# A change to a kernel

A Trainium2 kernel in raw Bass. Each change is traced through the code before it is run; then its result is given, and at the end why.

## The inputs

From the reference program:

~~~python
D_MODEL = 1024
BATCH = 1
SEQ = 1024
DEPTH = 1
N_MIXERS = 2
MLSTM_HEADS = 4
MLSTM_DK = 128
MLSTM_DV = D_MODEL // MLSTM_HEADS
MLSTM_CHUNK = 128
QK_WIDTH = MLSTM_HEADS * MLSTM_DK
V_WIDTH = MLSTM_HEADS * MLSTM_DV
N_GATE_COLS = 4 * MLSTM_HEADS
MLSTM_IN_WIDTH = 2 * QK_WIDTH + 2 * V_WIDTH + N_GATE_COLS
FORGET_BIAS = 3.0
POOL_WINDOWS = (2, 4, 8, 16)
POOL_GROUPS = len(POOL_WINDOWS)
POOL_GROUP_WIDTH = D_MODEL // POOL_GROUPS
D_FF = 4 * D_MODEL
PLE_DIM = 256
N_MLSTM_LAYERS = (DEPTH + N_MIXERS - 1) // N_MIXERS
N_POOL_LAYERS = DEPTH // N_MIXERS
EPS = 1e-6
RWKV_HEADS = 8
RWKV_HEAD_DIM = 64
RWKV_WIDTH = RWKV_HEADS * RWKV_HEAD_DIM
DECAY_LORA = 64
ICLR_LORA = 64
GN_EPS = 64e-5
ATT_HEADS = 8
ATT_HEAD_DIM = 64
ATT_WIDTH = ATT_HEADS * ATT_HEAD_DIM
KV_LATENT = 128
IDX_HEADS = 8
IDX_HEAD_DIM = 64
TOPK_MAX = 256
Q_BLOCK = 128
NUM_BUCKETS = 32
MAX_DISTANCE = 128
NORM_EPS = 1e-6
N_SHIFT = 3 * RWKV_WIDTH + DECAY_LORA + ICLR_LORA
N_IN = sum(COL_SIZES)
def setup_inputs(seed=0):
    out = dict(first_inputs(seed))
    for name, value in second_inputs(seed + 1).items():
        if name != "x":
            out[name + "_2"] = value
    return out
def setup_inputs(seed=0):
    import zlib
    import numpy as np
    out = dict(_drawn_inputs(seed))
    spreads = {}
    factors = {'norm_ple': 8.0,
     'ple_gate_b': 8.0,
     'ada_b_2': 5.023,
     'norm_g_2': 4.541,
     'w2_2': 5.173,
     'a0_2': 2.76,
     'k_k_2': 74.681,
     'k_a_2': 3.061,
     'lnx_g_2': 58.431,
     'lnx_b_2': 200.0,
     'kv_norm_g_2': 8.0,
     'w_uk_2': 4.048,
     'rel_bias_2': 23.42}
    for name, (base, spread) in spreads.items():
        noise = np.random.default_rng([zlib.crc32(name.encode()), seed]).standard_normal(out[name].shape)
        drawn = base * np.exp(spread * noise) if base else spread * noise
        out[name] = __import__('jax').numpy.asarray(drawn.astype(out[name].dtype))
    for name, factor in factors.items():
        out[name] = (out[name] * factor).astype(out[name].dtype)
    return out
~~~

## The kernel

This version passes the check below. Parts that the changes do not touch are left out, as marked.

~~~python
import numpy as np
import concourse.bass as bass
from concourse import mybir
from concourse.alu_op_type import AluOpType as ALU
F32 = mybir.dt.float32
F32R = mybir.dt.float32r
ACT = mybir.ActivationFunctionType
AX = mybir.AxisListType.X
P = 128
T = 1024
D = 1024
HALF = 512
KT = D // P
EPS = 1e-6
MH = 4
DV = D // MH
L = 128
NC = T // L
DK_SCALE = 128 ** -0.5
FF_GROUPS = 4
SLOTS = 4
ADA_COLS = 512
# ... lines 23 to 50 left out
QK, HSUM, VT, KTOK, SPARE = 0, 8, 16, 24, 28
# ... lines 52 to 87 left out
class Steps:
    def __init__(self, eng, sem):
        self.eng, self.sem, self.n = eng, sem, 0
    def done(self, ins):
        self.n += 1
        ins.then_inc(self.sem, 1)
# ... lines 94 to 112 left out
        S = new_semaphore(nc)
# ... lines 114 to 120 left out
    def loads(self, sp, weights, units, others=None):
# ... lines 122 to 179 left out
    def drain(self, eng, hf, units, take, credit=2, per_unit=None):
# ... lines 181 to 189 left out
def project(nc, m, name, weights, units, hi, lo, dst):
    st = Stream(nc, m, name)
    with nc.Block() as block:
# ... lines 193 to 205 left out
        def _(dve):
            for hf in range(2):
                dve.sem_inc(st.emptied[hf], 2)
            def take(n, s):
                for hf in range(2):
                    dve.wait_ge(st.products, n * 2 + (hf + 3))
                    to = m.chunk(dst + n, half(hf)) if isinstance(n, int) else m.chunk(dst, half(hf), plus=n)
                    nc.vector.tensor_copy(to, m.ps[:, 2 * s + hf, :]).then_inc(st.emptied[hf], 1)
# ... lines 214 to 218 left out
class Units:
    def __init__(self, nc, m, name, halves):
        S = new_semaphore(nc)
# ... lines 222 to 226 left out
    def load(self, sp, n, weights):
        if n >= SLOTS:
            sp.wait_ge(self.products, self.upto[n - SLOTS])
        sp.dma_start(self.m.raw4[:, n % SLOTS, :], weights).then_inc(self.loaded[n % SLOTS], 16)
    def hi(self, act, n):
        act.wait_ge(self.loaded[n % SLOTS], 16 * (n // SLOTS + 1))
        self.nc.scalar.copy(self.m.hi4[:, n % SLOTS, :], self.m.raw4[:, n % SLOTS, :]).then_inc(self.hi_ready, 1)
    def lo(self, pool, n):
        pool.wait_ge(self.hi_ready, n + 1)
        self.nc.gpsimd.tensor_tensor(self.m.lo4[:, n % SLOTS, :], self.m.raw4[:, n % SLOTS, :],
                                     self.m.hi4[:, n % SLOTS, :].bitcast(F32), ALU.subtract).then_inc(self.lo_ready, 1)
# ... lines 238 to 255 left out
    def half_product(self, pe, n, bank, hf, hi, lo, taken, before, ready=None):
# ... lines 257 to 266 left out
XR, XF, VSLOT = 32, 8, 28
# ... lines 268 to 270 left out
def load_scan_rows(sp, m, d, c, q):
    src = m.d["scan_rows"][q, scan_row(d, c):scan_row(d, c) + MH].rearrange("r t -> (r t)")
    sp.dma_start(m.tmp[:, 2 * q + d, :], src.partition_broadcast(P)).then_inc(m.rows_loaded[q][d], 16)
# ... lines 274 to 278 left out
def scan_decays(nc, m, act, u):
# ... lines 280 to 282 left out
    for h in range(MH):
        a = m.tmp[:, 4 + d, h * L:(h + 1) * L]
        ins = nc.scalar.activation(a, a, ACT.Exp, bias=m.gcols[:, 0, r + h:r + h + 1], scale=-1.0)
    ins.then_inc(m.decay_ready, 1)
def mlstm_front(nc, m):
    S = new_semaphore(nc)
# ... lines 289 to 295 left out
    taken, v_turned, v_copied, k_turned = S("in_bank_taken"), S("v_turned"), S("v_copied"), S("k_turned")
# ... lines 297 to 329 left out
    with nc.Block() as block:
# ... lines 331 to 411 left out
                    nc.tensor.matmul(m.ps[:, 5 + k, :], m.const("ones"), even[:, half(k - 1)], start=True, stop=True
                                     ).then_inc(summed, 1)
# ... lines 414 to 440 left out
        def _(act):
# ... lines 442 to 444 left out
            def square_x(k):
                to = (even, odd)[k] if k < 2 else sq[k % 2]
                if k >= 4:
                    act.wait_ge((even_added, odd_added)[k % 2], k // 2 - 1)
                nc.scalar.activation(to, m.chunk(XR + k), ACT.Square).then_inc(x_squared, 1)
# ... lines 450 to 461 left out
            step = Steps(act, astep)
            for n in range(2, FRONT):
                if n + 2 < FRONT:
                    st.hi(act, n + 2)
                if n == 4:
                    nc.scalar.activation(m.cact[:], m.pars("c"), ACT.Sigmoid).then_inc(sigmoid_ready, 1)
# ... lines 468 to 519 left out
        def _(dve):
            step = Steps(dve, dstep)
# ... lines 522 to 552 left out
            for n in range(1, FRONT):
                if V1 <= n < K1:
                    to = VSLOT + n % 4
                else:
                    to = QK + MH + n - K1 if n < Q1 else QK + n - Q1
# ... lines 558 to 576 left out
                if n == 4:
                    dve.wait_ge(sigmoid_ready, 1)
                    nc.vector.tensor_tensor(m.cact[:], m.cact[:], m.pars("c"), ALU.mult).then_inc(silu_ready, 1)
# ... lines 580 to 603 left out
def mlstm_scan(nc, m):
# ... lines 605 to 616 left out
    S = new_semaphore(nc)
# ... lines 618 to 639 left out
    with nc.Block() as block:
# ... lines 641 to 672 left out
        def _(act):
# ... lines 674 to 678 left out
            for u, (d, c, s) in enumerate(units):
# ... lines 680 to 683 left out
                if s < NC - 1:
                    for h in range(MH):
                        r = scan_row(d, c) + h
                        ins = nc.scalar.mul(wv[d][:, h, :], m.values[:, c, h, :], m.gcols[:, 1, r:r + 1])
                    ins.then_inc(wv_ready, 1)
# ... lines 689 to 738 left out
        def _(dve):
# ... lines 740 to 747 left out
            def normalizers(u):
# ... lines 749 to 758 left out
                if u >= first_half:
                    dve.wait_ge(den_ready, u + 1)
                    dve.wait_ge(first_taken, MH * (units.index((1 - d, c, NC - 1 - s)) + 1))
# ... lines 762 to 766 left out
            def update_states(u, hs):
                d, c, s = units[u]
                r = scan_row(d, c)
                for h in hs:
                    st, upd = states[MH * d + h], state_bank(u, h)
                    dve.wait_ge(state_ready, MH * u + h + 1)
                    if s == 0:
                        ins = nc.vector.tensor_copy(st, upd)
                    else:
                        ins = nc.vector.scalar_tensor_tensor(st, st, m.decay_b[:, r + h:r + h + 1], upd, ALU.mult, ALU.add)
                    ins.then_inc(state_updated, 1)
            probs(0)
            probs(1)
            for u, (d, c, s) in enumerate(units):
# ... lines 781 to 786 left out
                if s < NC - 1:
# ... lines 788 to 790 left out
                if s < NC - 1:
# ... lines 792 to 802 left out
PIECES = KT * (3 * D // ADA_COLS)
ATT_ORDER = [8, 9, 0, 1, 2, 3, 4, 5, 6, 7]
TAIL_HALVES = [2] * (2 * KT) + [1] * (2 * KT + 20)
PHASES, TURNS, PAIRS = 2 * FF_GROUPS, 7, 4
# ... lines 807 to 809 left out
P1, P2, P5, P6, P7, P3, P4 = range(TURNS)
# ... lines 811 to 816 left out
class Mlp:
    def __init__(self, nc, m, x_loaded):
        S = new_semaphore(nc)
# ... lines 820 to 823 left out
        self.x_summed, self.taken = S("mlp_x_summed"), S("mlp_bank_taken")
# ... lines 825 to 834 left out
    def ring_hi(self, s):
        j = s % RING
        return self.m.hi4[:, j, 0:HALF] if j < SLOTS else self.m.rounded(RING_HIGH + j - SLOTS, half(0))
    def ring_lo(self, s):
        j = s % RING
        return self.m.hi4[:, j, HALF:2 * HALF] if j < SLOTS else self.m.rounded(RING_HIGH + j - SLOTS, half(1))
    def ring_raw(self, s):
        j = s % RING
        return self.m.wbuf[:, SLOTS + j, HALF:2 * HALF] if j < SLOTS else self.m.chunk(RING_HIGH + j - SLOTS, half(1))
    def a11(self, o):
        return self.m.raw4[:, o, 0:HALF]
    def a12(self, o):
        return self.m.raw4[:, o, HALF:2 * HALF]
# ... lines 848 to 853 left out
    def weights_raw(self, s):
        _, i, o = where(s)
        if i == P1:
            return self.a11(o)
        if i == P2:
            return self.a12(o)
        if i == P4:
# ... lines 861 to 866 left out
    def c12(self, o):
        return self.m.tmp[:, 2 + o, :]
# ... lines 869 to 872 left out
def taken_before(f):
    return 44 * (f // 2) + 16 * (f % 2)
def sums_made(f, i, o):
    return 16 * f + {P5: 2 * o + 1, P6: 2 * o + 2, P7: 8 + o + 1, P3: 12 + o + 1}[i]
def copies_made(f, i, o):
    return 12 * (f // 2) + {P1: 0, P5: PAIRS, P6: 2 * PAIRS}[i] + o + 1
# ... lines 879 to 886 left out
    hi, lo = {(0, 0): (B11, B21), (1, 0): (T2, OP_HI[0]), (1, 1): (T1, T3), (0, 1): (T4, B22)}[k // 4, hf]
    return quarter(hi, k % 4), quarter(lo, k % 4)
# ... lines 889 to 894 stand in the diff
                                   m.rounded(OX + k).bitcast(F32), ALU.mult, ALU.subtract).then_inc(m.o_lo, 1)
def wait_weights_lo(mlp, eng, s):
    q = s % 2
    eng.wait_ge(mlp.w_lo[q], mlp.w_lo_0[q] + s // 2 + 1)
def wait_operand_used(mlp, eng, f, i, o):
    a = 16 * (f // 2)
    if f == 0:
        need = {P1: o + 1, P2: 3 * o + 7, P5: 3 * o + 6, P6: 3 * o + 7, P3: 3 * o + 6}.get(i)
        if need is not None:
            eng.wait_ge(mlp.x_summed, need)
    else:
        need = {P1: 3 * o + 1, P2: 12 + o + 1, P5: 3 * o + 3, P6: 12 + o + 1, P3: 3 * o + 3}.get(i)
        if need is not None:
            eng.wait_ge(mlp.h_summed, mlp.h_summed_0 + a + need)
def block_one_tail(nc, m):
    S = new_semaphore(nc)
    W0, P0, A0 = KT, 2 * KT, 4 * KT
    NA = 10
    st = m.tail
    J_W, J_P, J_A = 2 * W0, 2 * P0, 2 * P0 + 2 * KT
    LAST = PHASES - 1
    LO_LAST = 6
    x_loaded, taken = [S(f"tail_x_loaded{k}") for k in range(KT)], S("tail_bank_taken")
    mlp = Mlp(nc, m, x_loaded)
    o_hi, o_lo, o_ready = m.o_hi, m.o_lo, S("og_ready")
    h_squared, h_steps, h_rooted, h_normed = S("head_squared"), S("head_steps"), S("head_rooted"), S("head_normed")
    h_turned, h_gated, g_hi = S("head_turned"), S("head_gated"), S("gated_hi")
    g_lo, g_lo_last = S("gated_lo"), S("gated_lo_last")
    mlp.relu, mlp.relu_0 = h_normed, NC
    mlp.squared, mlp.squared_0 = h_squared, NC * MH
    mlp.copied, mlp.copied_0 = o_ready, 2 * KT
    mlp.op_hi, mlp.op_hi_0 = g_hi, 2 * KT
    mlp.op_lo, mlp.op_lo_0 = g_lo_last, 2 * (KT - LO_LAST)
    mlp.w_lo, mlp.w_lo_0 = [mlp.w_lo_even, g_lo], [0, 2 * LO_LAST]
    mlp.h_summed, mlp.h_summed_0 = h_gated, 2 * KT
    mlp.w_hi, mlp.w_hi_0 = o_hi, KT
    mlp.x_made, mlp.x_made_0 = h_rooted, 1
# ... lines 932 to 935 left out
    ada_loaded, ada_added, ada_turned = [S(f"ada_loaded{q}") for q in range(3)], S("ada_added"), S("ada_turned")
    mod_steps = S("mod_steps")
# ... lines 938 to 948 left out
    qabs_products, qabs_emptied = S("qabs_products"), [S(f"qabs_emptied{q}") for q in range(2)]
    R = [m.tmp[:, hf, :] for hf in range(2)]
# ... lines 951 to 958 stand in the diff
    ss = m.gcols[:, 0, 0:NC * MH]
    hot, relb, brow = m.xtra[0:32, 0:NDIST], m.xtra[0:32, NDIST:NDIST + AH], m.xtra[0:AH, HALF:HALF + NDIST]
    ckv_r = [m.tmp[:, 2 + hf, :] for hf in range(2)]
# ... lines 962 to 967 stand in the diff
        if n < P0:
            return m.d["w_out"][n - W0]
        if n < A0:
            return m.d["w_pgate"][(n - P0) % KT]
        return m.d["w_att"][ATT_ORDER[(n - A0) % NA]]
    with nc.Block() as block:
        @block.sync
        def _(sp):
            def ada(i):
# ... lines 977 to 982 stand in the diff
                    sp.wait_ge(res_ready, hf * KT + k + 1)
                    sp.dma_start(m.d["residual"][k][:, half(hf)], m.chunk(TX + k, half(hf))).then_inc(res_stored, 16)
            def after_attention_unit(i):
# ... lines 986 to 992 left out
                elif i == 2:
                    store_residual(0)
                elif i == 8:
                    sp.wait_ge(bias_copied, 1)
                    sp.dma_start(m.d["bias_rows"], brow).then_inc(bias_stored, 16)
                elif i == 10:
# ... lines 999 to 1001 left out
                elif i == 12:
# ... lines 1003 to 1007 left out
                elif i == 11:
                    store_residual(1)
                elif i == 13:
# ... lines 1011 to 1013 left out
            def load_top(f, o):
                if f == 0:
                    sp.wait_ge(st.products, st.upto[P0 - SLOTS + o])
                else:
                    sp.wait_ge(mlp.summed, sums_made(f - 1, P3, o))
                    wait_weights_lo(mlp, sp, PER_PHASE * (f - 1) + PAIRS * P2 + o)
                sp.wait_ge(mlp.top_loaded[o], 16 * (f + 1))
                sp.dma_start(m.raw4[:, o, :], m.d["w_mlp"][KT * f + o]).then_inc(mlp.top_loaded[o], 16)
            def load_low(f, o):
                if f == 0:
                    sp.wait_ge(st.products, J_P)
                else:
                    sp.wait_ge(mlp.summed, sums_made(f - 1, P7, o))
                    wait_weights_lo(mlp, sp, PER_PHASE * (f - 1) + PAIRS * P4 + o)
# ... lines 1028 to 1035 left out
                sp.dma_start(mlp.whole(OP_UP[i]), m.d["mlp_lo"][i]).then_inc(mlp.stored[i], 16)
            def reload_hi(f, i):
                sp.dma_start(mlp.whole(OP_HI[(TURNS * f + i) % 3]), m.d["mlp_hi"][i]).then_inc(mlp.hi_loaded[(TURNS * f + i) % 3], 16)
# ... lines 1039 to 1048 stand in the diff
                        sp.wait_ge(mlp.products, PER_PHASE * f + PAIRS * (i + 1))
                        if f % 2 and f < LAST:
                            reload_lo({P3: P4, P4: P3}.get(i, i))
# ... lines 1052 to 1056 left out
                                load_top(f + 1, o)
                        if f < LAST and i == P3:
                            for o in range(PAIRS):
# ... lines 1060 to 1068 stand in the diff
                st.load(sp, n, source(n))
                if n == W0 + SLOTS - 1:
# ... lines 1071 to 1076 stand in the diff
                    sp.wait_ge(mlp.products, MP)
                    for k in range(2):
                        sp.dma_start(m.chunk(PR + k), m.d["pT"][k]).then_inc(p_loaded, 16)
                        sp.dma_start(m.chunk(PW + k).rearrange("p (n j) -> p n j", n=KT),
                                     m.d["w_ple"].rearrange("n p (k j) -> k p n j", k=2)[k]).then_inc(p_loaded, 16)
                after_attention_unit(n - SLOTS - A0)
# ... lines 1083 to 1086 left out
        def _(pe):
# ... lines 1088 to 1091 left out
            def token_sums(bank, tile):
                return nc.tensor.matmul(m.ps[:, bank, :], m.const("ones"), tile, start=True, stop=True)
            def turn_heads(f):
                for hf in range(2):
                    q = 2 * f + hf
                    pe.wait_ge(h_normed, 4 * hf + 4)
                    if q >= 4:
                        pe.wait_ge(h_gated, q - 3)
                    for c in range(4):
                        last = nc.tensor.transpose(m.ps[:, 4 + q % 4, c * P:(c + 1) * P],
                                                   m.chunk(HS + 4 * hf + c, slice(f * P, (f + 1) * P)), m.const("ident"))
                    last.then_inc(h_turned, 1)
            def gated_ready(hf):
                def wait(k):
                    if k < LO_LAST:
                        pe.wait_ge(g_lo, 2 * k + hf + 1)
# ... lines 1108 to 1119 stand in the diff
                                        start=True, stop=True)
            def block_spread(bank, stat, t, col):
                return nc.tensor.matmul(m.ps[:, bank, t * P:(t + 1) * P], stat[:, col:col + 1].to_broadcast([P, P]),
                                        m.const("ident"), start=True, stop=True)
# ... lines 1124 to 1130 left out
            for n in range(2, W0):
                full(n, OX, ORAW)
                for f in T_AFTER.get(n, ()):
# ... lines 1134 to 1139 stand in the diff
                    if i == P1:
                        if f == 0:
                            pe.wait_ge(taken, J_P - 4 + o + 1)
                        else:
# ... lines 1144 to 1150 stand in the diff
                            pe.wait_ge(mlp.taken, t - 2 * PAIRS + o + 1)
                    elif i in (P5, P6):
                        pe.wait_ge(mlp.taken, t + o + 1)
                    elif i in (P7, P3):
# ... lines 1155 to 1157 left out
                else:
                    if i == P1:
                        pe.wait_ge(mlp.taken, t - PAIRS + o + 1)
                    elif i == P2:
                        pe.wait_ge(mlp.taken, t - 2 * PAIRS + o + 1)
                    else:
                        of = {P5: P2, P6: P1, P7: P6, P3: P5, P4: P7}[i]
                        pe.wait_ge(mlp.taken, t + PAIRS * of + o + 1)
            def wait_operand(f, i, k):
                if is_split(f):
                    pe.wait_ge(mlp.op_lo, mlp.op_lo_0 + PAIRS * split_before(f, i) + k + 1)
                elif k == 0:
                    pe.wait_ge(mlp.hi_loaded[(TURNS * f + i) % 3], 16 * hi_loads(f, i))
                    pe.wait_ge(mlp.stored[i], 32 + 16 * (f // 2))
            def mlp_product(s):
# ... lines 1173 to 1175 left out
                out = mlp.bank2(o) if i in (P2, P5, P3) else mlp.bank1(o)
                for k in range(4):
# ... lines 1178 to 1180 left out
                    first, onto = i in (P1, P2, P5) and k == 0, i not in (P1, P2, P5)
# ... lines 1182 to 1185 left out
            for s in range(MP):
                f, i, o = where(s)
                if s == 3:
                    pe.wait_ge(h_gated, 2 * KT)
# ... lines 1190 to 1199 stand in the diff
                if i == 0:
                    pe.wait_ge(p_lo, 2)
# ... lines 1202 to 1209 left out
            def gate_sums(k):
                h, t = divmod(k, 4)
                pe.wait_ge(x2_added, 2 * KT - 2)
                ins = block_sum(S1[h], t, k)
                if k == KT - 1:
                    ins.then_inc(summed, 1)
            def gate_spread(k):
                if k == 4:
                    pe.wait_ge(inverse, 3)
                if k >= 4:
                    for t in (2 * (k % 2), 2 * (k % 2) + 1):
                        ins = block_spread(7 - (k - 4) // 2, token_stat, t, 4 * ((k - 4) // 2) + t)
                    if k % 2:
                        ins.then_inc(spread, 1)
            def join_sums(hf):
                def issue(k):
# ... lines 1226 to 1228 left out
                    if k < 4:
                        block_sum(S2[hf], k, k)
                        ins = block_sum(S1[hf], k, 4 + k)
                        if k == 3:
                            ins.then_inc(j_summed, 1)
                return issue
            def join_spread(hf):
                def issue(k):
                    if k == 4:
                        pe.wait_ge(j_inverse, hf + 1)
                    if k >= 4:
                        q = k // 2 - 2
                        for t in (2 * (k % 2), 2 * (k % 2) + 1):
                            ins = block_spread(7 - q, join_stat[hf], t, 4 * q + t)
                        if k % 2:
                            ins.then_inc(j_spread, 1)
                return issue
            gate_hooks = {1: gate_sums, 2: gate_spread, KT + 3: join_sums(0), KT + 4: join_spread(0)}
            for i in range(2 * KT):
                hf, u = divmod(i, KT)
                n, j = P0 + i, J_P + i
                if i < 4:
                    pe.wait_ge(mlp.taken, taken_before(PHASES) - PAIRS + i + 1)
# ... lines 1252 to 1258 left out
                elif i >= 6:
                    embedding(i - 2)
            embedding(2 * KT - 2)
            def turn(bank, chunk, hf, done):
                for t in range(4):
                    last = nc.tensor.transpose(m.ps[:, bank, t * P:(t + 1) * P],
                                               m.chunk(chunk, slice(hf * HALF + t * P, hf * HALF + (t + 1) * P)), m.const("ident"))
# ... lines 1266 to 1277 left out
            def after_unit(i):
                hf, u = divmod(i, NA)
                if u == 2:
                    pe.wait_ge(ckv_squared, hf + 1)
                    nc.tensor.matmul(m.ps[:, 4, :], m.const("ones"), ckv_r[hf], start=True, stop=True).then_inc(ckv_summed, 1)
# ... lines 1283 to 1304 left out
        def _(act):
            def make_and_square(j):
                k, hf = divmod(j - J_W, 2)
                x = m.chunk(TX + k, half(hf))
# ... lines 1309 to 1314 stand in the diff
            def weights_hi(s):
                f, i, o = where(s)
                if s >= RING:
                    act.wait_ge(mlp.products, s - RING + 1)
                elif s < SLOTS:
                    act.wait_ge(st.products, st.upto[P0 - SLOTS + s])
                else:
                    act.wait_ge(st.products, J_P)
                if i in (P1, P2):
                    act.wait_ge(mlp.top_loaded[o], 16 * (f + 2))
                elif i == P4:
# ... lines 1326 to 1329 left out
            def operand_hi(t):
# ... lines 1331 to 1338 left out
                elif o == 0 and b:
                    act.wait_ge(st.products, J_P)
                if f == 0:
                    if i in (P1, P2, P3):
                        act.wait_ge(mlp.x_made, mlp.x_made_0 + {P1: 2 * o + 1, P2: 2 * o + 9, P3: 2 * o + 10}[i])
                    else:
                        act.wait_ge(mlp.x_summed, {P5: o + 1, P6: 3 * o + 6, P7: 3 * o + 5, P4: 3 * o + 7}[i])
                elif i in (P1, P2, P3):
                    act.wait_ge(mlp.squared, mlp.squared_0 + a + {P1: 0, P2: 12, P3: 4}[i] + o + 1)
                else:
                    act.wait_ge(mlp.h_summed, mlp.h_summed_0 + a + {P5: 3 * o + 1, P6: 3 * o + 3, P7: 3 * o + 2, P4: 12 + o + 1}[i])
                nc.scalar.copy(mlp.hi(f, i, o), mlp.raw(f, i, o)).then_inc(mlp.op_hi, 1)
            def square_hidden(f, i, o):
                g = f // 2
                if i == P4:
                    act.wait_ge(mlp.taken, taken_before(f) + 12 + o + 1)
                    h = mlp.raw(1, P2, o)
                else:
                    act.wait_ge(mlp.relu, mlp.relu_0 + 12 * g + {P2: 0, P7: 4, P3: 8}[i] + o + 1)
                    h = {P2: mlp.raw(1, P1, o), P7: mlp.c22(o), P3: mlp.c12(o)}[i]
                nc.scalar.activation(h, h, ACT.Square).then_inc(mlp.squared, 1)
            def keep_bank(f, i, o):
                act.wait_ge(mlp.products, PER_PHASE * f + PAIRS * (i + 1) if i == P1 else PER_PHASE * f + PAIRS * i + o + 1)
                if i == P1:
                    if f == 0 and o == 0:
                        act.wait_ge(mlp.stored[P1], 32)
                    to, bank = mlp.raw(1, P1, o), mlp.bank1(o)
                elif i == P5:
                    to, bank = mlp.c22(o), mlp.bank2(o)
                else:
# ... lines 1369 to 1372 left out
                    to, bank = mlp.c12(o), mlp.bank1(o)
                nc.scalar.copy(to, bank).then_inc(mlp.copied, 1)
            def second_input(e):
                k, hf = X2_ORDER[e]
                x = m.chunk(TX + k, half(hf))
                act.wait_ge(mlp.taken, taken_before(LAST) + PAIRS * (P2, P7, P3, P4)[e // 4] + e % 4 + 1)
                if e < 4:
                    act.wait_ge(mlp.products, PER_PHASE * LAST + PAIRS * (P1 + 1))
                elif e < 8:
                    act.wait_ge(mlp.products, PER_PHASE * LAST + PAIRS * (P5 + 1))
                elif e >= 12:
# ... lines 1384 to 1387 left out
                elif e in (2, 3):
                    act.wait_ge(x2_added, e - 1)
                elif e >= 6:
# ... lines 1391 to 1395 left out
            def square_heads(c):
                for h in range(MH):
                    n = c * MH + h
                    if n >= 16:
                        act.wait_ge(h_squared, n - 15)
                    nc.scalar.activation(m.tflat[:, (n % 16) * DV:(n % 16 + 1) * DV], m.chunk(HS + c, slice(h * DV, (h + 1) * DV)),
                                         ACT.Square, accum_out=ss[:, n:n + 1]).then_inc(h_squared, 1)
# ... lines 1403 to 1407 left out
            def rounded_heads(f):
                for hf in range(2):
                    act.wait_ge(h_gated, 2 * f + hf + 1)
# ... lines 1411 to 1413 left out
            for n in range(W0):
# ... lines 1415 to 1425 left out
            output_gates(W0 - 1)
            for f in T_AFTER[W0 - 1]:
                rounded_heads(f)
            for n in range(W0, P0):
                if n + 2 < P0:
                    st.hi(act, n + 2)
                else:
                    weights_hi(n + 2 - P0)
                for hf in range(2):
                    make_and_square(2 * n + hf)
                if n == W0 + 5:
# ... lines 1437 to 1445 left out
            for s in range(MP):
# ... lines 1447 to 1452 left out
                if f % 2 == 0 and i == P2:
                    keep_bank(f, P1, o)
# ... lines 1455 to 1460 left out
                if s:
                    if f % 2 == 0 and i in (P2, P7, P3, P4):
# ... lines 1463 to 1482 left out
            def rounded_input(hf, k):
                act.wait_ge(y_ready, hf * KT + k + 1)
                nc.scalar.activation(m.rounded(AH_T + k, half(hf)), m.chunk(AL_T + k, half(hf)), ACT.Identity,
                                     bias=m.mod[:, k:k + 1]).then_inc(h_hi, 1)
# ... lines 1487 to 1541 left out
        def _(pool):
# ... lines 1543 to 1610 left out
            for i in range(2 * KT):
# ... lines 1612 to 1615 left out
                if i == 0:
                    st.lo(pool, P0 + 2)
                    st.lo(pool, P0 + 3)
                elif i == 1:
                    st.lo(pool, P0 + 4)
                else:
                    st.lo(pool, P0 + i + 3)
# ... lines 1623 to 1630 left out
        def _(dve):
            def rest_of_second_input(r):
# ... lines 1633 to 1635 left out
                dve.wait_ge(mlp.products, PER_PHASE * LAST + PAIRS * ((P2, P7, P3, P4)[r // 4] + 1))
# ... lines 1637 to 1667 left out
            def sum_weights(s):
# ... lines 1669 to 1679 left out
                elif i == P7:
                    nc.vector.tensor_tensor(mlp.ring_raw(s), mlp.a11(o), mlp.a21(o), ALU.subtract).then_inc(mlp.summed, 1)
                elif i == P3:
# ... lines 1683 to 1687 left out
            def take_hidden(s):
                f, i, o = where(s)
                t, g = taken_before(f), f // 2
                dve.wait_ge(mlp.products, s + 1)
                if i == P2:
                    h = mlp.raw(1, P1, o)
                    dve.wait_ge(mlp.copied, mlp.copied_0 + copies_made(f, P1, o))
# ... lines 1695 to 1700 left out
                elif i == P7:
# ... lines 1702 to 1707 left out
                elif i == P3:
# ... lines 1709 to 1713 left out
                elif i == P4:
                    if f == 0 and o == 0:
                        dve.wait_ge(mlp.stored[P2], 32)
                    nc.vector.scalar_tensor_tensor(mlp.raw(1, P2, o), mlp.bank1(o), 0.0, R[0], ALU.max, ALU.mult).then_inc(mlp.taken, 1)
            def take_output(s):
                f, i, o = where(s)
                k, hf = {P1: (o, 0), P2: (o, 0), P5: (o + 4, 1), P6: (o, 1), P7: (o + 4, 1), P3: (o, 1), P4: (o + 4, 0)}[i]
                x = m.chunk(TX + k, half(hf))
                dve.wait_ge(mlp.products, s + 1)
                dve.wait_ge(mlp.taken, taken_before(f) + PAIRS * i + o - 3)
                nc.vector.tensor_tensor(x, mlp.bank2(o) if i in (P2, P5, P3) else mlp.bank1(o), x, ALU.add).then_inc(mlp.taken, 1)
            def sum_hidden(f, o):
                a = 16 * (f // 2)
                b11, t1, t2, t3 = mlp.raw(1, P1, o), mlp.raw(1, P5, o), mlp.raw(1, P6, o), mlp.raw(1, P7, o)
# ... lines 1728 to 1735 left out
            def sum_hidden_last(f, o):
# ... lines 1737 to 1741 left out
                nc.vector.tensor_tensor(mlp.raw(1, P4, o), mlp.raw(1, P2, o), mlp.raw(1, P6, o), ALU.subtract).then_inc(mlp.h_summed, 1)
            def gate_heads(f):
                for hf in range(2):
# ... lines 1745 to 1748 left out
                    nc.vector.scalar_tensor_tensor(o, m.ps[:, 4 + q % 4, :], m.par("head_norm", f), o, ALU.mult, ALU.mult
                                                   ).then_inc(h_gated, 1)
            def rest_of_last_heads(f):
                for hf in range(2):
# ... lines 1753 to 1758 stand in the diff
                for hf in range(2):
                    j = 2 * n + hf
# ... lines 1761 to 1763 left out
                if n == 1:
                    dve.wait_ge(h_squared, NC * MH)
# ... lines 1766 to 1770 left out
                if n in (2, 3):
                    for c in range(4 * n - 8, 4 * n - 4):
                        hc = m.chunk(HS + c).rearrange("p (h v) -> p h v", h=MH)
                        nc.vector.tensor_tensor(hc, hc, ss[:, c * MH:(c + 1) * MH].unsqueeze(2).to_broadcast([P, MH, DV]),
# ... lines 1775 to 1782 stand in the diff
                    j = 2 * n + hf
                    x = m.chunk(TX + k, half(hf))
                    if hf == 0:
                        dve.wait_ge(x_loaded[k], 16)
                    dve.wait_ge(st.products, j + 1)
# ... lines 1788 to 1793 stand in the diff
                if n == P0 - 1:
                    weights_lo(1)
            sum_inputs(KT - 1)
            operand_lo(PAIRS)
            operand_lo(PAIRS + 1)
# ... lines 1799 to 1819 stand in the diff
                    if where(s - 1)[0] % 2 == 0:
                        take_hidden(s - 1)
                    else:
                        take_output(s - 1)
                if s == 4:
                    for hf in range(2):
                        dve.wait_ge(summed, hf + 1)
# ... lines 1827 to 1834 stand in the diff
                    e, q, u = where(s - 2)
                    if e % 2 == 0 and q == P3:
                        sum_hidden(e, u)
                    if e % 2 == 0 and q == P4:
                        sum_hidden_last(e, u)
                if 2 * PAIRS <= s + OP_LO_LEAD < MP:
# ... lines 1841 to 1854 stand in the diff
                if f == LAST and i == P5 and o:
                    rest_of_second_input(o - 1)
# ... lines 1857 to 1860 left out
                if f == LAST and i == P4 and o == 0:
                    rest_of_second_input(7)
                if f == LAST and i == P4 and o >= 2:
# ... lines 1864 to 1897 left out
            def join_variance(hf):
                v2, v1 = join_stat[hf][:, 0:4], join_stat[hf][:, 4:8]
# ... lines 1900 to 1906 stand in the diff
                nc.vector.reciprocal(join_stat[hf], join_stat[hf]).then_inc(j_inverse, 1)
            def joined(hf, k):
# ... lines 1909 to 1912 left out
            def rest_of_joined(hf, k):
                dve.wait_ge(h_hi, hf * KT + k + 1)
                y = m.chunk(AL_T + k, half(hf))
                nc.vector.scalar_tensor_tensor(m.rounded(AL_T + k, half(hf)), y, m.mod[:, k:k + 1],
# ... lines 1917 to 1990 left out
def score_rows(m, b):
    n = P * (b + 1)
    if b == T // P - 1:
# ... lines 1994 to 2010 left out
def select_and_project(nc, m):
    S = new_semaphore(nc)
    st = m.hn
    idx_ready, relu_done, relu_used, masked = S("idx_ready"), S("relu_done"), S("relu_used"), S("idx_masked")
    relus = ([m.tflat[:, q * T:(q + 1) * T] for q in range(4)] + [m.chunk(KW), m.xtra[:, 0:T]]
             + [m.wflat[:, (2 * SLOTS - 2 + q) * 1024:(2 * SLOTS - 1 + q) * 1024] for q in range(2)])
    NR = len(relus)
    index_units = [(b, h) for b in range(2, T // P) for h in range(AH)]
    NI = len(index_units)
    topk_step, marked, selected, taken = S("topk_step"), S("rows_marked"), S("selected"), S("hn_bank_taken")
# ... lines 2021 to 2037 left out
    S1 = m.xtra[:, 0:T + 1]
    lora_w = m.xtra[:, T + 32:T + 32 + 2 * P]
# ... lines 2040 to 2050 left out
    with nc.Block() as block:
# ... lines 2052 to 2093 left out
        def _(pool):
            def mix(n):
# ... lines 2096 to 2098 left out
                nc.gpsimd.tensor_tensor(dst, dst, S1[:, 0:T], ALU.add).then_inc(shifted, 1)
            st.lo(pool, 0)
            st.lo(pool, 1)
            for j in range(HALVES):
# ... lines 2103 to 2132 left out
                if p is not None:
                    pool.wait_ge(e2_ready, p + 1)
                    nc.gpsimd.tensor_tensor(R, R, X, ALU.mult).then_inc(r_ready, 1)
                    nc.gpsimd.tensor_copy(m.pl[:, p, :], X[:, RL - 1:T:RL]).then_inc(ends_ready, 1)
# ... lines 2137 to 2188 left out
        def _(act):
            def drain_mixed(j):
# ... lines 2191 to 2200 left out
                nc.scalar.mul(S1[:, 1 + hf * HALF:1 + (hf + 1) * HALF], m.ps[:, j % 4, :], m.par("mu", unit)).then_inc(taken, 1)
            def drain_plain(j):
# ... lines 2203 to 2206 left out
                nc.scalar.activation(m.tmp[:, i % 2, :], m.ps[:, j % 4, :], HN_FUNCS[HN_ORDER[n]]).then_inc(taken, 1)
                act.wait_ge(taken, j + 1)
                act.dma_start(m.d["hn_out"][HN_ORDER[n], hf], m.tmp[:, i % 2, :]).then_inc(stored[i % 2], 16)
# ... lines 2210 to 2286 left out
        def _(dve):
# ... lines 2288 to 2304 left out
            for i, (b, h) in enumerate(index_units):
                n = P * (b + 1)
                acc, wi = score_rows(m, b), m.wi[:, b, h:h + 1]
                dve.wait_ge(relu_done, i + 1)
                if h == 0:
                    ins = nc.vector.tensor_scalar(acc, relus[i % NR][:, 0:n], wi, None, ALU.mult)
                else:
                    dve.wait_ge(relu_used, i)
                    ins = nc.vector.scalar_tensor_tensor(acc, relus[i % NR][:, 0:n], wi, acc, ALU.mult, ALU.add)
                ins.then_inc(relu_used, 1)
                if h == AH - 1:
                    dve.wait_ge(relu_used, i + 1)
                    nc.vector.tensor_tensor(acc[:, n - P:n], acc[:, n - P:n], m.const("causal"), ALU.add).then_inc(masked, 1)
# ... lines 2318 to 2324 left out
            nc.vector.tensor_scalar(rest_mu, m.pars("mu"), -1.0, 1.0, ALU.mult, ALU.add).then_inc(consts_ready, 1)
            nc.vector.tensor_scalar(rest_ka, m.pars("k_a"), -1.0, 1.0, ALU.mult, ALU.add).then_inc(consts_ready, 1)
# ... lines 2327 to 2347 left out
def sparse_attention(nc, m):
    S = new_semaphore(nc)
# ... lines 2350 to 2367 left out
    PAIRS = N // 2
# ... lines 2369 to 2376 left out
    with nc.Block() as block:
# ... lines 2378 to 2451 left out
        def _(act):
# ... lines 2453 to 2471 left out
            for u, (b, h) in enumerate(units):
# ... lines 2473 to 2475 left out
                nc.scalar.copy(pt[u % 4][:, 0:P * (b + 1)], m.psflat[:, 4 * HALF:4 * HALF + P * (b + 1)]).then_inc(copied, 1)
# ... lines 2477 to 2494 left out
        def _(dve):
            nc.vector.memset(sel0[:, 0:P], 0.0)
            nc.vector.tensor_scalar(sel0[:, P:2 * P], m.const("causal"), -1.0, DROP, ALU.is_lt, ALU.mult).then_inc(sel_ready, 1)
# ... lines 2498 to 2543 left out
def rwkv_scan(nc, m):
    S = new_semaphore(nc)
# ... lines 2546 to 2606 left out
    with nc.Block() as block:
# ... lines 2608 to 2801 left out
        def _(pool):
            nc.gpsimd.memset(st, 0.0).then_inc(zero_state, 1)
            nc.gpsimd.memset(m.xtra[:], 0.0).then_inc(y1_cleared, 1)
# ... lines 2805 to 2962 left out
def finish_outputs(nc, m, out):
    S = new_semaphore(nc)
# ... lines 2965 to 2973 left out
    taken, merged, m_hi, m_lo = S("finish_bank_taken"), S("merged"), S("merged_hi"), S("merged_lo")
# ... lines 2975 to 2984 left out
    def pair_product(pe, j, n, out_chunk, hf, hi, lo, ready=None, tiles=range(4)):
# ... lines 2986 to 3002 left out
    with nc.Block() as block:
# ... lines 3004 to 3028 left out
        def _(pe):
            for n, (p, hf) in enumerate(unit):
                nc.tensor.matmul(m.ps[:, n, :], m.const("head_ones"), rwkv(p, hf), start=True, stop=True).then_inc(meaned, 1)
            for n in range(N):
                pe.wait_ge(squared, n + 1)
                nc.tensor.matmul(m.ps[:, n, :], m.const("head_ones"), gsq[n], start=True, stop=True).then_inc(summed, 1)
# ... lines 3035 to 3049 left out
                    last = nc.tensor.matmul(m.ps[:, 4 + hf, t:t + 1], S1[hf][:, t * P:(t + 1) * P], m.const("ones")[:, 0:1],
                                            start=True, stop=True)
# ... lines 3052 to 3185 left out
        def _(dve):
# ... lines 3187 to 3247 left out
            for i in range(2 * KT):
# ... lines 3249 to 3254 left out
                nc.vector.scalar_tensor_tensor(x, m.ps[:, j % 4, :], m.mod[:, 16 + u:17 + u], x, ALU.mult, ALU.add).then_inc(taken, 1)
# ... lines 3256 to 3305 left out
    m.tmp = sb("tmp", [P, 8, HALF])
    m.xtra = sb("xtra", [P, 3 * HALF])
# ... lines 3308 to 3312 left out
    m.mod, m.gain2, m.cact = sb("mod", [P, 24]), sb("gain2", [P, 8]), sb("cact", [P, 8])
    m.relfar, m.wi = sb("relfar", [P, AH]), sb("wi", [P, 8, AH])
    m.pl = sb("pl", [P, RP, 16])
    m.ps = nc.alloc_psum_tensor("ps", [P, 8, HALF], F32)
# ... lines 3317 to 3326 left out
    m.const = lambda name: m.consts[:, CCOL[name]:CCOL[name] + dict(CONSTS)[name]]
    m.par = lambda name, k: m.params[:, PCOL[name] + k:PCOL[name] + k + 1]
    m.par_at = lambda name, i: m.params[:, bass.ds(i + PCOL[name], 1)]
    m.pars = lambda name: m.params[:, PCOL[name]:PCOL[name] + dict(PARAMS)[name]]
# ... lines 3331 to 3348 left out
    for name, stage in stages:
# ... lines 3350 to 3407 left out
~~~

## The check

Each version is built for the chip and then run in the instruction-level simulator with its race detector on. The run must end, and the outputs must be finite and agree with the reference within bounds. A version can fail by a data race, a semaphore race, a deadlock, NaN or inf, wrong values, a read of memory that it has not written, or a refusal by the build. The simulator fills memory that was never written with NaN and refuses most reads of bytes that still belong to an earlier tile. The race detector takes semaphore waits and drains, with what follows from them, as order. Queue order serves between TensorE's matmuls and transposes, except in the row-tile case below; on another engine it does not order a compute instruction's write after an earlier compute instruction's read, whatever the distance. It also counts as data races, when nothing orders them, two engines on one PSUM bank and 32-partition quadrant, reads included; two matmuls from different row tiles of one tiling mode into one bank and quadrant; and two Pool instructions in which different Q7 cores both read or both write the same 16 partitions, the cores being counted from each operand's start partition. A wait on an engine's compute instruction covers its earlier compute instructions. Most reads of SBUF or PSUM bytes last written under another tensor's name are refused, padding included.

## Change 1, to the kernel above

~~~diff
--- before.py
+++ after.py
@@ -889,6 +889,7 @@
 X2_ORDER = [(o, 0) for o in range(4)] + [(o + 4, 1) for o in range(4)] + [(o, 1) for o in range(4)] + [(o + 4, 0) for o in range(4)]
 X2_REST_ORDER = X2_ORDER[0:8] + X2_ORDER[12:16] + X2_ORDER[8:12]
 OG_EARLY = 2
+ADA_FIRST = 2
 def rest_of_gate_input(nc, m, dve, k):
     dve.wait_ge(m.o_hi, k + 1)
     nc.vector.scalar_tensor_tensor(m.rounded(ORAW + k), m.chunk(ORAW + k), m.par("norm_mix", k),
@@ -951,8 +952,8 @@
     sq = [m.tmp[:, 2 + q, :] for q in range(2)]
     S1 = [m.tmp[:, 4 + hf, :] for hf in range(2)]
     S2 = [m.tmp[:, 6 + hf, :] for hf in range(2)]
-    acc = [m.tmp[:, 6 + q, :] for q in range(2)]
-    stage = [m.xtra[:, q * ADA_COLS:(q + 1) * ADA_COLS] for q in range(3)]
+    acc = [m.tmp[:, 6, :], m.tmp[:, 7, :], m.tmp[:, 2, :], m.xtra[:, 0:HALF], m.xtra[:, HALF:T], m.tmp[:, 6, :]]
+    stage = [m.xtra[:, T:T + ADA_COLS], m.tmp[:, 0, :], m.tmp[:, 1, :]]
     work = [m.xtra[:, q * HALF:(q + 1) * HALF] for q in range(3)]
     g_join = m.gain2
     token_stat, join_stat = m.gcols[:, 1, 0:8], [m.gcols[:, 1, 8 + 8 * hf:16 + 8 * hf] for hf in range(2)]
@@ -962,6 +963,8 @@
     T_AFTER = {4: (0, 1), 5: (2, 3), 6: (4, 5), 7: (6, 7)}
     def ada_piece(i):
         return i % KT, i // KT
+    def ada_pieces(n):
+        return range(4 * (n - ADA_FIRST), 4 * (n - ADA_FIRST) + 4) if ADA_FIRST <= n < ADA_FIRST + PIECES // 4 else range(0)
     def source(n):
         if n < W0:
             return m.d["w_in"][FRONT + n]
@@ -977,6 +980,8 @@
                 k, b = ada_piece(i)
                 if i >= 3:
                     sp.wait_ge(ada_added, i - 2)
+                elif i:
+                    sp.wait_ge(h_squared, NC * MH)
                 sp.dma_start(stage[i % 3], m.d["w_ada"][k][:, b * ADA_COLS:(b + 1) * ADA_COLS]).then_inc(ada_loaded[i % 3], 16)
             def store_residual(hf):
                 for k in range(KT):
@@ -1039,10 +1044,11 @@
             def feed_mlp():
                 for o in range(PAIRS):
                     load_top(0, o)
+                    if o == 0:
+                        for i in ada_pieces(P0 - SLOTS + 1):
+                            ada(i)
                 for o in range(PAIRS):
                     load_low(0, o)
-                for i in range(3):
-                    ada(i)
                 store_operand(0)
                 for f in range(PHASES):
                     for i in range(TURNS if f < LAST else P4):
@@ -1060,9 +1066,6 @@
                                 load_low(f + 1, o)
                         if f == 0 and i + 1 < TURNS:
                             store_operand(i + 1)
-                        for q in ((i,) if i < P4 else (i, i + 1)):
-                            if KT * f + 3 + q < PIECES:
-                                ada(KT * f + 3 + q)
             for sem in m.scan_only:
                 sp.sem_clear(sem)
             for n in range(SLOTS, st.units):
@@ -1071,6 +1074,8 @@
                     sp.wait_ge(st.products, J_W)
                     for k in range(KT):
                         sp.dma_start(m.chunk(TX + k), m.d["xT"][k]).then_inc(x_loaded[k], 16)
+                for i in ada_pieces(n - SLOTS + 1):
+                    ada(i)
                 if n == P0 - 1:
                     feed_mlp()
                 if n == P0 + SLOTS - 1:
@@ -1108,12 +1113,16 @@
                     else:
                         pe.wait_ge(g_lo_last, 2 * (k - LO_LAST) + hf + 1)
                 return wait
-            def ada_columns(c):
-                pe.wait_ge(ada_added, KT * (c + 1))
-                pe.wait_ge(mlp.taken, taken_before(c + 1) - 2 * PAIRS + 1)
-                for t in range(4):
-                    ins = nc.tensor.matmul(m.ps[:, PAIRS, t:t + 1], acc[c % 2][:, t * P:(t + 1) * P], m.const("ones")[:, 0:1],
-                                           start=True, stop=True)
+            def ada_columns(q):
+                pe.wait_ge(ada_added, 3 * KT * (q + 1))
+                if q == 0:
+                    pe.wait_ge(h_gated, 2 * KT)
+                else:
+                    pe.wait_ge(mod_steps, 1)
+                for c in range(3):
+                    for t in range(4):
+                        ins = nc.tensor.matmul(m.ps[:, PAIRS, 4 * c + t:4 * c + t + 1], acc[3 * q + c][:, t * P:(t + 1) * P],
+                                               m.const("ones")[:, 0:1], start=True, stop=True)
                 ins.then_inc(ada_turned, 1)
             def block_sum(tile, t, col):
                 return nc.tensor.matmul(m.ps[:, 6, col:col + 1], tile[:, t * P:(t + 1) * P], m.const("ones")[:, 0:1],
@@ -1134,6 +1143,10 @@
                     turn_heads(f)
             for n in range(W0, P0):
                 full(n, GH_T, GL_T, gated_ready if n == W0 else None)
+                if n == W0:
+                    ada_columns(0)
+                if n == P0 - 2:
+                    ada_columns(1)
             def wait_bank(f, i, o):
                 t = taken_before(f)
                 if f % 2 == 0:
@@ -1144,7 +1157,8 @@
                             pe.wait_ge(mlp.taken, t - PAIRS + o + 1)
                     elif i == P2:
                         if f == 0:
-                            pe.wait_ge(h_gated, 2 * KT)
+                            if o == 0:
+                                pe.wait_ge(mod_steps, 2)
                             if o >= 2:
                                 pe.wait_ge(variance, o - 1)
                         else:
@@ -1190,10 +1204,6 @@
                     for hf in range(2):
                         pe.wait_ge(x_added, 2 * KT - 3 + hf)
                         token_sums(6 + hf, S1[hf]).then_inc(summed, 1)
-                if 1 <= f <= 6 and i == P1 and o == 1:
-                    ada_columns(f - 1)
-                if 1 <= f <= 6 and i == P2 and o == 0:
-                    pe.wait_ge(mod_steps, f)
                 mlp_product(s)
             def embedding(i):
                 hf, u = divmod(i, KT)
@@ -1309,6 +1319,8 @@
                 act.wait_ge(taken, j + 1)
                 to = quarter((B11, T3)[hf], k) if k < 4 else quarter((B21, B22)[hf], k - 4)
                 nc.scalar.mul(m.chunk(*to), x, m.par("norm_mlp", k)).then_inc(mlp.x_made, 1)
+                if j == J_W + 2:
+                    act.wait_ge(ada_turned, 1)
                 if 2 <= k:
                     act.wait_ge(x_added, 2 * k + hf - 3)
                 nc.scalar.activation(sq[hf] if k else S1[hf], x, ACT.Square).then_inc(x_squared, 1)
@@ -1753,6 +1765,21 @@
                     dve.wait_ge(g_hi, 2 * f + hf + 1)
                     nc.vector.tensor_tensor(m.rounded(GL_T + f, half(hf)), m.chunk(GL_T + f, half(hf)),
                                             m.rounded(GH_T + f, half(hf)).bitcast(F32), ALU.subtract).then_inc(g_lo_last, 1)
+            def ada(i):
+                k, c = ada_piece(i)
+                to = acc[c]
+                dve.wait_ge(ada_loaded[i % 3], 16 * (i // 3 + 1))
+                if k == 0:
+                    if c == 5:
+                        dve.wait_ge(ada_turned, 1)
+                    nc.vector.tensor_scalar(to, stage[i % 3], m.cact[:, 0:1], None, ALU.mult).then_inc(ada_added, 1)
+                else:
+                    dve.wait_ge(ada_added, i)
+                    nc.vector.scalar_tensor_tensor(to, stage[i % 3], m.cact[:, k:k + 1], to, ALU.mult, ALU.add).then_inc(ada_added, 1)
+            def mod_columns(q):
+                dve.wait_ge(ada_turned, q + 1)
+                nc.vector.tensor_tensor(m.mod[:, 12 * q:12 * q + 12], m.ps[:, PAIRS, 0:12], m.pars("ada_b")[:, 12 * q:12 * q + 12],
+                                        ALU.add).then_inc(mod_steps, 1)
             for k in range(OG_EARLY, KT):
                 rest_of_gate_input(nc, m, dve, k)
             for n in range(W0):
@@ -1775,8 +1802,11 @@
                                                 ALU.mult).then_inc(h_normed, 1)
                 for f in T_AFTER.get(n, ()):
                     gate_heads(f)
-            for f in range(LO_LAST, KT):
-                rest_of_last_heads(f)
+                if n == W0 - 1:
+                    for f in range(LO_LAST, KT):
+                        rest_of_last_heads(f)
+                for p in ada_pieces(n):
+                    ada(p)
             for n in range(W0, P0):
                 k = n - W0
                 for hf in range(2):
@@ -1788,6 +1818,12 @@
                     nc.vector.tensor_tensor(x, m.ps[:, j % 4, :], x, ALU.add).then_inc(taken, 1)
                 if k:
                     sum_inputs(k - 1)
+                if n == W0 + 1:
+                    mod_columns(0)
+                if n == P0 - 1:
+                    mod_columns(1)
+                for p in ada_pieces(n):
+                    ada(p)
                 if n == W0 + 6:
                     for t in range(PAIRS):
                         operand_lo(t)
@@ -1799,21 +1835,6 @@
             weights_lo(3)
             operand_lo(PAIRS + 2)
             operand_lo(PAIRS + 3)
-            def ada(i):
-                k, c = ada_piece(i)
-                to = acc[c % 2]
-                dve.wait_ge(ada_loaded[i % 3], 16 * (i // 3 + 1))
-                if k == 0:
-                    if c >= 2:
-                        dve.wait_ge(ada_turned, c - 1)
-                    nc.vector.tensor_scalar(to, stage[i % 3], m.cact[:, 0:1], None, ALU.mult).then_inc(ada_added, 1)
-                else:
-                    dve.wait_ge(ada_added, i)
-                    nc.vector.scalar_tensor_tensor(to, stage[i % 3], m.cact[:, k:k + 1], to, ALU.mult, ALU.add).then_inc(ada_added, 1)
-            def mod_columns(c):
-                dve.wait_ge(ada_turned, c + 1)
-                nc.vector.tensor_tensor(m.mod[:, 4 * c:4 * c + 4], m.ps[:, PAIRS, 0:4], m.pars("ada_b")[:, 4 * c:4 * c + 4], ALU.add
-                                        ).then_inc(mod_steps, 1)
             for s in range(MP):
                 f, i, o = where(s)
                 if s:
@@ -1827,8 +1848,6 @@
                         nc.vector.tensor_scalar(R[hf], m.ps[:, 6 + hf, :], 1.0 / D, EPS, ALU.mult, ALU.add).then_inc(variance, 1)
                 if s == 10:
                     root_inverse(1)
-                if 1 <= f <= 6 and i == P1 and o == 2:
-                    mod_columns(f - 1)
                 if s + SUM_LEAD < MP:
                     sum_weights(s + SUM_LEAD)
                 if s >= 2:
@@ -1841,14 +1860,10 @@
                     operand_lo(s + OP_LO_LEAD)
                 if s + W_LO_LEAD < MP:
                     weights_lo(s + W_LO_LEAD)
-                if f < 6 and o == 0:
-                    ada(KT * f + i)
-                if f < 6 and i == P4 and o == 2:
-                    ada(KT * f + KT - 1)
                 if f == 6 and i == P2 and o == 0:
                     step = Steps(dve, mod_steps)
-                    step.n = 6
-                    dve.wait_ge(mod_steps, 6)
+                    step.n = 2
+                    dve.wait_ge(mod_steps, 2)
                     step.done(nc.vector.scalar_tensor_tensor(g_join[:], m.mod[:, 8:16], 1.0, m.pars("norm_g"),
                                                              ALU.add, ALU.mult))
                     step.done(nc.vector.tensor_tensor(g_join[:], g_join[:], m.pars("norm_final"), ALU.mult))
@@ -1900,7 +1915,7 @@
                 dve.wait_ge(j_summed, hf + 1)
                 nc.vector.tensor_scalar(v2, m.ps[:, 6, 0:4], 1.0 / D, None, ALU.mult).then_inc(mod_steps, 1)
                 nc.vector.tensor_scalar(v1, m.ps[:, 6, 4:8], 1.0 / D, EPS, ALU.mult, ALU.add).then_inc(mod_steps, 1)
-                dve.wait_ge(mod_steps, 10 + 2 * hf)
+                dve.wait_ge(mod_steps, 6 + 2 * hf)
                 nc.vector.scalar_tensor_tensor(v2, v1, EPS, v2, ALU.mult, ALU.add).then_inc(j_var, 1)
             def join_inverse(hf):
                 dve.wait_ge(j_rooted, hf + 1)
~~~

### Trace

1. Hunks in order.
 - `ADA_FIRST = 2` is new.
 - `acc` becomes six tiles: tmp 6, tmp 7, tmp 2, xtra[0:512], xtra[512:1024], tmp 6 again. `stage` becomes xtra[1024:1536], tmp 0, tmp 1.
 - `ada_pieces(n)` gives four piece numbers per unit.
 - SP `ada`: pieces 1 and 2 wait on `h_squared`.
 - `feed_mlp`: loads `ada_pieces(P0 - SLOTS + 1)` after `load_top(0, 0)`. The three preloads and the per-turn loads go.
 - SP unit loop: `for i in ada_pieces(n - SLOTS + 1): ada(i)`.
 - PE `ada_columns(q)`: twelve columns of bank 4, called after units W0 and P0-2. The MLP calls go, and P2 waits on `mod_steps` 2.
 - ACT waits `ada_turned` 1 at j = J_W + 2.
 - DVE: `ada` and `mod_columns` move into the unit loops, and the `mod_steps` constants drop by 4.

2. Constants: KT = 8, W0 = 8, P0 = 16, A0 = 32, SLOTS = 4, PIECES = 8 * 6 = 48. `ada_pieces(n)` is non-empty for 2 <= n < 14. n = 2 gives 0..3, n = 7 gives 20..23, n = 8 gives 24..27, n = 13 gives 44..47. DVE runs n = 0..15, so it processes each of the 48 pieces once.

3. tmp before the first loads: `square_heads` writes all of `tflat`, 16 * 256 = 4096 columns. SP pieces 1 and 2 wait `h_squared` NC * MH = 32, the last square. Piece 0 goes to xtra, which the squares do not touch. DVE waits `h_squared` at n == 1, before its first write to tmp 6 at n = 2. Tiles 0, 1, 6, 7 and 2 are therefore free of ACT's squares.

4. Is the stage reuse ordered in the first pass? Piece i waits `ada_added` i - 2, so piece i - 3, the previous user of that slot, has been consumed. DVE waits `ada_loaded[i % 3]` 16 * (i // 3 + 1), with at most one load in flight per slot. Piece 47 needs 256 on slot 2, from pieces 2, 5, ..., 47: sixteen loads. This closes for the first issue of each piece.

5. acc reuse: acc[5] is tmp 6, last read by `ada_columns(0)`. DVE waits `ada_turned` 1 at c == 5, k == 0. acc[2] is tmp 2 = sq[0], which ACT first writes at k = 1, hf = 0, that is j = J_W + 2, exactly where `act.wait_ge(ada_turned, 1)` stands. k = 0 writes S1 (tmp 4, 5) instead. Each accumulation waits `ada_added` i before reading the previous result. All three close.

6. Bank 4: `turn_heads` uses banks 4..7, and `ada_columns(0)` waits `h_gated` 16, the last DVE read of them. Units use banks j % 4. `mod_columns(0)` reads the bank after `ada_turned` 1; `ada_columns(1)` waits `mod_steps` 1; P2 o = 0, the first bank-4 writer of the MLP, waits `mod_steps` 2. No two engines share the bank unordered.

7. Deadlock? PE after unit 8 needs `ada_added` 24, which DVE reaches at n = 7 using pieces 20..23. SP issues those at n = 10, after `st.load(10)`. After unit 14 PE needs 48; DVE at n = 13 needs pieces 44..47. SP issues these in `feed_mlp` at n = 15, after `load_top(0, 0)`, which waits for unit 12's products. PE reaches unit 14 once DVE has taken unit 12. DVE calls `mod_columns(1)` at n = 15, after unit 14. No cycle appears.

8. `mod_steps`: two from `mod_columns`, two from `step` with `step.n = 2`, then two per `join_variance`: 6 and 8. `6 + 2 * hf` matches. Any other wait on this semaphore is in left-out lines.

9. Is each piece issued once on SP? The loop is `for n in range(SLOTS, st.units)`, and it continues past P0: it holds `if n == P0 + SLOTS - 1` and `after_attention_unit(n - SLOTS - A0)`.
 - n = 4: `ada_pieces(1)`, empty. n = 5: pieces 0..3.
 - n = 15: `ada_pieces(12)` = 40..43, then `feed_mlp()`, which issues `ada_pieces(16 - 4 + 1)` = `ada_pieces(13)` = 44..47.
 - n = 16: after `st.load`, `ada_pieces(16 - 3)` = `ada_pieces(13)` = 44..47 again.
 Nothing at n = 16 skips it. Pieces 44..47 are loaded a second time, after `feed_mlp` has returned, when `ada_added` already stands at 48. From n = 17 the range is empty.

10. What orders the second copies? Their waits are `ada_added` 42, 43, 44 and 45, all met long before. 44 % 3 = 2 and 47 % 3 = 2, so the repeats of 44 and 47 both write tmp 1. In the first issue, 47's wait for `ada_added` 45 proved that 44 had landed and been read. In the second issue it proves nothing about the new DMA. The Trainium skill's DMA page says that two DMAs on the same engine and queue are not ordered, and that only the completion semaphore orders them. SP waits on no `ada_loaded` count between them, so these are two unordered writes of the same SBUF bytes.

11. Other victims of the repeats: 46 writes tmp 0 = R[0], 44 and 47 write tmp 1 = R[1], 45 writes xtra[1024:1536] = `work[2]`. They start after the products of phase 7's turn P3. The last printed R reads, `take_hidden` in phase 6, lie behind `mlp.taken` and then products, so those are ordered. No printed DVE wait on `ada_loaded` covers the second loads: those waits end at 16 * 16 and are spent. Any later use of tmp 0, tmp 1 or `work[2]` in this block, and of `m.tflat` or xtra in `select_and_project`, has no printed wait on `ada_loaded` for them. The users of `work` are in left-out lines, so corrupted values there stay a possibility only.

12. The extra increments on `ada_loaded` meet no remaining printed wait, so a semaphore race is less direct. The first passes of all pieces, the banks and the accumulators hold up. The fault is the four repeated loads at n = 16, certain on every schedule because the loop arithmetic is static. It shows first as a race on tmp 1 between the repeats of 44 and 47, or between a repeat and later users of tmp 0, tmp 1 or xtra. Wrong values would follow only if a live tile is overwritten. The forecast is a data race.

Verdict before the run: it fails with a data race (chance of passing: 6 in 100).

### Result

The version failed with a data race.

~~~text
RaceCondition: Single-core race (core 0)
WRITE(tmp) without proper synchronization with prior op WRITE(tmp) that updates ada_loaded2 to 272, but this WRITE only waited on ada_loaded2 >= 256. Both are SDMA packets (numbered per (queue, engine) ring, over the whole run, in the order their producers registered them): prior is packets on HWDGE queue of SP (qSPDynamicHW) engines 0,1,2,3,4,5,6,7,8,9,10,11,12,13,14,15 (#278 on engine 0); current is packets on HWDGE queue of SP (qSPDynamicHW) engines 0,1,2,3,4,5,6,7,8,9,10,11,12,13,14,15 (#281 on engine 0): same ring (engine 0), but no packet from #278 up to (not including) #281 carries DMB  [cut]
Prior Instruction I-3244 :  SP DMACopy wait:S[ada_added]>=42 out=[dt.float32@tmp_set+512:[[4096, 128], [1, 512]]] in=[dt.float32@w_ada_set+1575424:[[3072, 128], [1, 512]]] queue=qSPDynamicHW mode=Copy oob_is_err=True cce_op=AluOpType.bypass single_packet=False ant_dge_precooked=True  update:S[ada_loaded2]+=16
Current Instruction I-3250 :  SP DMACopy wait:S[ada_added]>=45 out=[dt.float32@tmp_set+512:[[4096, 128], [1, 512]]] in=[dt.float32@w_ada_set+2755072:[[3072, 128], [1, 512]]] queue=qSPDynamicHW mode=Copy oob_is_err=True cce_op=AluOpType.bypass single_packet=False ant_dge_precooked=True  update:S[ada_loaded2]+=16
~~~

## Trying a fix

Steps 9 and 10 found it: I-3244 repeats piece 44 (`ada_added` 42, slot 2 to 272), and I-3250 repeats piece 47 (`ada_added` 45), both writing tmp 1. A repair can issue 44..47 once; the unit loop is restricted because `feed_mlp` loads them in time.

~~~diff
--- before.py
+++ after.py
@@ -1075,5 +1075,5 @@
                     for k in range(KT):
                         sp.dma_start(m.chunk(TX + k), m.d["xT"][k]).then_inc(x_loaded[k], 16)
-                for i in ada_pieces(n - SLOTS + 1):
+                for i in ada_pieces(n - SLOTS + 1) if n < P0 else ():
                     ada(i)
                 if n == P0 - 1:
~~~

The unit loop now issues 0..43 for n up to 15 and `feed_mlp` issues 44..47, so each slot gets sixteen loads and ends at 256, the count DVE waits for. No first issue moves, so no new wait cycle arises. The remaining risk is a fault hidden so far: an unprinted user of xtra or tmp that relied on the old placement, or wrong modulation values. The printed accumulators, banks and counts agree, so passing is likely. Chance of passing: 83 in 100.

The patched version passed the check.

The run confirms that issuing 44..47 once ends the race, and that no other fault blocks the check; the patched version was not run on a chip. The patch cures the fault and adds no wait. It gives up nothing of the change, as only the repeated copies go. Dropping the issue in `feed_mlp` instead would move the last pieces to n = 16, after its MLP loads.

## Why change 1 failed

The deciding rule is in the message and in the Trainium skill's DMA page: one ring does not order two writes; the completion semaphore does. Before the change each piece was issued once, three ahead and the rest under `KT * f + 3 + q < PIECES`, so each reuse wait was fresh.

On a chip the two writes can land in either order. Whether a late copy hits live data in `tmp` or `work[2]` rests on left-out lines, so harm is unclear (not run).

The trace in hindsight. The trace's forecast was right, and by the real cause: steps 9 and 10 decided it and hold.

Step 12 left open whether the pair or a later user would be met first; the message settles it for the pair. Steps 8 and 11 rested partly on left-out lines, as they said. The patched version supports steps 3 to 8 in the simulator, since it keeps those lines unchanged, and its pass shows that the check finds no second fault behind the repeats.

To carry over. When loads are moved from one loop into another and some are also issued by a helper called inside it, list the indices each trip issues up to the loop's real end; a repeated DMA whose reuse waits ask for counts already reached is not ordered by them after the other repeats on its slot, and needs another wait if nothing else orders it.
